# A change to a kernel

A Trainium2 kernel in Tile. Each change is traced through the code before it is run; then its result is given, and at the end why.

## The inputs

From the reference program:

~~~python
D_MODEL = 1024
BATCH = 1
SEQ = 256
DEPTH = 1
EPS = 1e-6
ROPE_THETA = 500000.0
ROPE_FRACTION = 4
ROT_HEAD_DIM = 64
ROPE_DIM = ROT_HEAD_DIM // ROPE_FRACTION
Q_BLOCK = 128
MAX_POS_OFFSET = 2048
DA_HEADS = 4
DA_QK_DIM = 64
DA_V_DIM = 2 * DA_QK_DIM
DA_WIDTH = DA_HEADS * DA_V_DIM
DS_HEADS = 8
DS_KV_HEADS = 2
DS_HEAD_DIM = 64
DS_WIDTH = DS_HEADS * DS_HEAD_DIM
IDX_HEADS = 8
IDX_DIM = 64
TOPK_MAX = 256
MEM_TOKENS = 256
MEM_HEADS = 4
MEM_HEAD_DIM = 128
MEM_WIDTH = MEM_HEADS * MEM_HEAD_DIM
PEER_HEADS = 8
PEER_N_KEYS = 128
PEER_N_EXPERTS = PEER_N_KEYS * PEER_N_KEYS
PEER_QUERY_DIM = 128
PEER_HALF = PEER_QUERY_DIM // 2
PEER_TOPK = 16
PEER_CHUNK = 128
DA_Q_COLS = DA_HEADS * 2 * DA_QK_DIM
DA_K_COLS = DA_HEADS * 2 * DA_QK_DIM
DA_V_COLS = DA_WIDTH
DS_Q_COLS = DS_WIDTH
DS_K_COLS = DS_KV_HEADS * DS_HEAD_DIM
DS_V_COLS = DS_KV_HEADS * DS_HEAD_DIM
IX_Q_COLS = IDX_HEADS * IDX_DIM
IX_K_COLS = IDX_DIM
IX_W_COLS = IDX_HEADS
GATE_COLS = 2 * D_MODEL
def setup_inputs(seed=0):
    out = dict(first_inputs(seed))
    for name, value in second_inputs(seed + 1).items():
        if name != "x":
            out[name + "_2"] = value
    return out
def setup_inputs(seed=0):
    import zlib
    import numpy as np
    out = dict(_drawn_inputs(seed))
    spreads = {}
    factors = {'da_subln_g': 3.205,
     'gate_bias': 5.436,
     'norm_mem_g': 8.0,
     'mem_kv_norm_g': 6.952,
     'norm_ffn_g': 2.803,
     'ffn_conv_b_2': 8.0,
     'ple_gate_norm_2': 5.828,
     'rw_a0_2': 4.268,
     'rw_k_k_2': 3.586,
     'rw_k_a_2': 2.727,
     'rw_ln_w_2': 3.106,
     'rw_ln_b_2': 8.0,
     'mla_q_norm_2': 8.0,
     'mla_kv_norm_2': 4.988}
    for name, (base, spread) in spreads.items():
        noise = np.random.default_rng([zlib.crc32(name.encode()), seed]).standard_normal(out[name].shape)
        drawn = base * np.exp(spread * noise) if base else spread * noise
        out[name] = __import__('jax').numpy.asarray(drawn.astype(out[name].dtype))
    for name, factor in factors.items():
        out[name] = (out[name] * factor).astype(out[name].dtype)
    return out
~~~

## The kernel

This version passes the check below. Parts that the changes do not touch are left out, as marked.

~~~python
import math
from contextlib import ExitStack
import numpy as np
import concourse.bacc as bacc
import concourse.bass as bass
import concourse.tile as tile
from concourse import mybir
from concourse._compat import with_exitstack
from concourse.bass_utils import run_bass_kernel_spmd
from concourse.masks import make_identity
F32 = mybir.dt.float32
F32R = mybir.dt.float32r
I32 = mybir.dt.int32
U32 = mybir.dt.uint32
AF = mybir.ActivationFunctionType
OP = mybir.AluOpType
AX = mybir.AxisListType.X
PSUM = bass.MemoryType.PSUM
S = 256
D = 1024
EPS = 1e-6
NEG = -1e30
BIGNEG = -3e38
TWO_PI = 2.0 * math.pi
C1 = 6.28125
C2 = float(np.float32(np.floor((TWO_PI - C1) * 2.0**21) / 2.0**21))
C3 = float(np.float32(TWO_PI - C1 - C2))
PI_SAFE = 3.1415925
# ... lines 29 to 35 stand in the diff
PROJ_W = [512, 512, 512, 512, 392, 512, 512, 512, 512, 512]
COLS = {}
NCOL = 0
for _n, _w in (
    ("norm_mix", 8), ("norm_mem", 8), ("mem_kv", 8), ("norm_ffn", 8), ("subln", 1),
    ("attn0", 8), ("attn1", 8), ("ffn0", 8), ("ffn1", 8), ("pg0", 8), ("pg1", 8),
    ("q_norm", 3), ("kv_norm", 2),
    ("mu", 12), ("mu_wa", 1), ("mu_g", 2), ("w0", 4), ("a0", 4), ("k_k", 4), ("k_a", 4), ("r_k", 4),
    ("cw0", 66), ("cw1", 66), ("cb0", 22), ("cb1", 22),
):
    COLS[_n] = (NCOL, _w)
    NCOL += _w
def blocks(w, kpc, widths):
    k, n = w.shape
    assert sum(widths) == n and k % (128 * kpc) == 0
    out = []
    o = 0
    for wd in widths:
        for c in range(k // (128 * kpc)):
            b = w[c * kpc * 128:(c + 1) * kpc * 128, o:o + wd]
            out.append(b.reshape(kpc, 128, wd).transpose(1, 0, 2).reshape(-1))
        o += wd
    return np.ascontiguousarray(np.concatenate(out))
def blocks_m(w, mt, mper):
    k, n = w.shape
    nk, nm = k // 128, n // mt
    assert k % 128 == 0 and n % mt == 0 and nm % mper == 0
    b = w.reshape(nk, 128, nm // mper, mper, mt).transpose(2, 1, 3, 0, 4)
    return np.ascontiguousarray(b.reshape(-1))
def percol(v):
    v = np.asarray(v).reshape(-1)
    return v.reshape(-1, 128).T
def pad_col(v, n=128):
    o = np.zeros((n, 1), np.float32)
    o[:len(v), 0] = v
    return o
def pack(i):
    f = {}
    f["x"] = i["x"][0]
    f["mem"] = i["mem"][0]
    f["pos"] = np.ascontiguousarray(np.stack([i["positions"][0], i["positions_2"][0]], 0).reshape(2, 2, 128).transpose(2, 0, 1).reshape(128, 4))
    w = i["w_in"][0]
    dsq = w[:, 1536:2048].reshape(D, 2, 4, 64).transpose(0, 2, 1, 3).reshape(D, 512)
    ixk = w[:, 2816:2880]
    w = np.concatenate([
        w[:, 0:512], w[:, 512:1024], dsq, w[:, 2304:2816],
        w[:, 2048:2176], ixk, ixk, w[:, 2176:2304], w[:, 2880:2888],
        w[:, 1024:1536], w[:, 2888:4936],
    ], 1)
    f["w_in"] = blocks(w, 4, PROJ_W)
    f["w_ba"] = blocks(i["w_branch_a"][0], 4, [512, 512])
    wb = i["w_branch_b"][0].reshape(2, 4, 64, D).transpose(1, 0, 2, 3).reshape(512, D)
    f["w_bb"] = blocks(wb, 4, [512, 512])
    f["w_out"] = blocks(i["w_out"][0], 4, [512, 512])
    f["w_mq"] = blocks_m(i["w_mem_q"][0], 128, 2)
    f["w_mk"] = blocks_m(i["w_mem_kv"][0][:, :512], 128, 2)
    f["w_mv"] = blocks(i["w_mem_kv"][0][:, 512:], 4, [512])
    f["w_mo"] = blocks(i["w_mem_o"][0], 4, [512, 512])
    f["w_pq"] = blocks_m(i["peer_w_q"][0], 128, 2)
    f["subk"] = np.ascontiguousarray(i["peer_sub_keys"][0].transpose(1, 3, 0, 2).reshape(128, 1024))
    f["u"] = np.ascontiguousarray(i["peer_u"][0].reshape(64, 2, 128, 8, 128).transpose(0, 4, 1, 3, 2).reshape(64, 128, 2048))
    f["v"] = np.ascontiguousarray(i["peer_v"][0].reshape(64, 2, 128, 1024).transpose(0, 2, 1, 3).reshape(64, 128, 2048))
    h = i["hyb_w_in_2"][0]
    f["w_hq"] = blocks_m(h[:, 0:1024], 128, 2)
    f["w_hv"] = blocks(h[:, 1024:1536], 4, [512])
    f["w_hr"] = blocks_m(h[:, 1536:3072], 128, 2)
    f["w_hl"] = blocks_m(h[:, 3072:3200], 128, 1)
    f["w_hg"] = blocks_m(h[:, 3200:3360], 80, 2)
# ... lines 104 to 149 left out
def block_kernel(ctx: ExitStack, tc: tile.TileContext, a: dict, out: bass.AP, start=0, stop=99):
    nc = tc.nc
    V, A, G, T = nc.vector, nc.scalar, nc.gpsimd, nc.tensor
    const = ctx.enter_context(tc.tile_pool(name="const", bufs=1))
    wraw = ctx.enter_context(tc.tile_pool(name="wraw", bufs=3))
    whi = ctx.enter_context(tc.tile_pool(name="whi", bufs=5))
    wlo = ctx.enter_context(tc.tile_pool(name="wlo", bufs=5))
    hT = ctx.enter_context(tc.tile_pool(name="hT", bufs=1))
    sm = ctx.enter_context(tc.tile_pool(name="sm", bufs=2))
    pa = ctx.enter_context(tc.tile_pool(name="pa", bufs=4, space=PSUM))
    pp = ctx.enter_context(tc.tile_pool(name="pp", bufs=4, space=PSUM))
    def pool(name, bufs):
        return tc.tile_pool(name=name, bufs=bufs, reuse_waits="tile")
    def acc(name="acc"):
        return pa.tile([128, 512], F32, name=name, tag="acc")
    def bank(name="bank"):
        return pp.tile([128, 512], F32, name=name, tag="bank")
# ... lines 167 to 186 left out
        V.tensor_scalar(out=v, in0=x, scalar1=mul, scalar2=add, op0=OP.mult, op1=OP.add)
        t = sm.tile([128, n], F32, name="rs_t", tag=f"rs_t{n}")
        V.tensor_scalar(out=t.bitcast(I32), in0=v.bitcast(I32), scalar1=1, scalar2=None, op0=OP.logical_shift_right)
        V.tensor_scalar(out=y.bitcast(I32), in0=t.bitcast(I32), scalar1=-1.0, scalar2=1597463007.0, op0=OP.mult, op1=OP.add)
        V.tensor_scalar(out=v, in0=v, scalar1=-0.5, scalar2=None, op0=OP.mult)
# ... lines 192 to 199 left out
    def plan_chunk(name, off, n, size, eng=None, pieces=None):
        for i in pieces if pieces is not None else range(-(-n // size)):
            where[name, off, i] = len(plan)
            plan.append((name, off, n, size, i, eng or V))
    def plan_a(name, kpc, widths, nk):
        off = 0
        for wd in widths:
            for _ in range(nk // kpc):
                plan_chunk(name, off, kpc * wd, (1024 // wd) * wd)
                off += 128 * kpc * wd
    def plan_b(name, nk, nm, mper, mt=128):
        sz = nk * mt
        for m0 in range(0, nm, mper):
            plan_chunk(name, m0 * 128 * sz, mper * sz, (1024 // sz) * sz)
# ... lines 214 to 229 left out
            hi = whi.tile([128, 1024], F32R, name="hi")
# ... lines 231 to 256 left out
        T.matmul(ps, l[0], r[0], start=first, stop=False)
        T.matmul(ps, l[0], r[1], start=False, stop=False)
        T.matmul(ps, l[1], r[0], start=False, stop=last)
    def lin_a(name, kpc, widths, xT, nk, cons):
        get = xT if callable(xT) else (lambda k: (xT[0][:, k, :], xT[1][:, k, :]))
        off = 0
        n0 = 0
        for wd in widths:
# ... lines 265 to 275 left out
            for t in range(2):
                cons(t, n0, wd, ps[t])
            n0 += wd
# ... lines 279 to 290 left out
    def split(ps, hi, lo, scale=None):
# ... lines 292 to 299 left out
        hi = p.tile([128, nk, 256], F32R, name=name + "h", tag=f"Th{nk}")
# ... lines 301 to 329 left out
    def add_resid(t, n0, wd, ps):
        V.tensor_tensor(out=xr[:, t, n0:n0 + wd], in0=xr[:, t, n0:n0 + wd], in1=ps[:, :wd], op=OP.add)
# ... lines 332 to 334 left out
        V.tensor_scalar(out=k, in0=ang, scalar1=1.0 / TWO_PI, scalar2=shift, op0=OP.mult, op1=OP.add)
# ... lines 336 to 339 left out
        V.scalar_tensor_tensor(out=r, in0=k, scalar=-C1, in1=ang, op0=OP.mult, op1=OP.add)
        V.scalar_tensor_tensor(out=r, in0=k, scalar=-C2, in1=r, op0=OP.mult, op1=OP.add)
        V.scalar_tensor_tensor(out=r, in0=k, scalar=-C3, in1=r, op0=OP.mult, op1=OP.add)
        if shift:
            V.tensor_scalar(out=r, in0=r, scalar1=shift * TWO_PI, scalar2=None, op0=OP.add)
        V.tensor_scalar(out=r, in0=r, scalar1=PI_SAFE, scalar2=-PI_SAFE, op0=OP.min, op1=OP.max)
        A.activation(out=dst, in_=r, func=AF.Sin)
# ... lines 347 to 370 left out
        A.activation(out=e_out, in_=sc[:, :nk], func=AF.Exp, scale=-1.0, bias=mx, accum_out=sums)
    def transpose_p(pool, p0, p1, name="pT"):
        ps = bank("pspt")
        T.transpose(ps[:, 0:128], p0, ident)
# ... lines 375 to 377 left out
        A.copy(out=pT, in_=ps[:, :384])
        return pT
    def stage_mix():
        with ExitStack() as es:
            p1 = es.enter_context(tc.tile_pool(name="mx1", bufs=1))
            p2 = es.enter_context(tc.tile_pool(name="mx2", bufs=2))
            p4 = es.enter_context(tc.tile_pool(name="mx4", bufs=3))
# ... lines 385 to 405 left out
            def cons(t, n0, wd, ps):
                ci = n0 // 512 if n0 < 2048 else (4 if n0 == 2048 else 5 + (n0 - 2440) // 512)
                if ci <= 4:
# ... lines 409 to 411 left out
                    A.copy(out=q[:, :nh * 64], in_=ps[:, :nh * 64])
                    if ci == 4:
                        A.copy(out=dsv[:, t, :], in_=ps[:, 256:384])
                        A.copy(out=ixw[:, t, :], in_=ps[:, 384:392])
# ... lines 416 to 428 left out
                elif ci == 5:
                    A.copy(out=dav[:, t, :], in_=ps)
# ... lines 431 to 496 left out
            for j in range(4):
                pso = acc("ob")
                for r in range(2):
                    pv = []
                    for t in range(2):
# ... lines 502 to 505 left out
                        e = p4.tile([128, 256], F32, name="es", tag="em")
                        sums = sm.tile([128, 1], F32, name="dss", tag="dss")
                        causal_softmax(p4, ps[:, :nk], nk, selb[:, t, :nk], 0.125, e[:, :nk], sums)
                        rs = sm.tile([128, 1], F32, name="dsr", tag="dsr")
                        V.reciprocal(out=rs, in_=sums)
                        pn = p4.tile([128, 256], F32, name="pn", tag="at")
                        V.tensor_scalar(out=pn[:, :nk], in0=e[:, :nk], scalar1=rs, scalar2=None, op0=OP.mult)
                        pv.append(pn)
                    pT = transpose_p(p2, pv[0][:, :128], pv[1])
                    o = pso[r * 64:(r + 1) * 64, 0:256]
                    T.matmul(o, dsv[:, 0, r * 64:(r + 1) * 64], pT[:, 0:256], start=True, stop=False)
                    T.matmul(o[:, 128:256], dsv[:, 1, r * 64:(r + 1) * 64], pT[:, 256:384], start=False, stop=True)
                split(pso[:, 0:256], obT[0][:, j, :], obT[1][:, j, :])
            mix = p1.tile([128, 2, D], F32, name="mix", tag="xs")
            def cons_a(t, n0, wd, ps):
                V.tensor_tensor(out=mix[:, t, n0:n0 + wd], in0=sg[:, t, n0:n0 + wd], in1=ps, op=OP.mult)
            def cons_b(t, n0, wd, ps):
                tmp = p4.tile([128, 512], F32, name="mixt", tag="qtok")
                V.tensor_tensor(out=tmp, in0=sg[:, t, D + n0:D + n0 + wd], in1=ps, op=OP.mult)
                G.tensor_tensor(out=mix[:, t, n0:n0 + wd], in0=mix[:, t, n0:n0 + wd], in1=tmp, op=OP.add)
            lin_a("w_ba", 4, [512, 512], oaT, 4, cons_a)
            lin_a("w_bb", 4, [512, 512], obT, 4, cons_b)
            mT = transpose_split(mix, 8, "mT")
            lin_a("w_out", 4, [512, 512], mT, 8, add_resid)
    def stage_mem():
        with ExitStack() as es:
            p1 = es.enter_context(tc.tile_pool(name="me1", bufs=1))
            p2 = es.enter_context(tc.tile_pool(name="me2", bufs=2))
            mem = p1.tile([128, 2, D], F32, name="mem")
            nc.sync.dma_start(mem, a["mem"].rearrange("(t p) d -> p t d", p=128))
            mT = norm_T(mem, "mem_kv", p1, "memT")
            kT = p1.tile([128, 4, 256], F32, name="mkT")
            def cons_k(m0, mc, ps):
                A.copy(out=kT[:, m0:m0 + mc, :].rearrange("p m n -> p (m n)"), in_=ps)
            lin_b("w_mk", 8, 4, 2, mT, cons_k)
            mv = p1.tile([128, 2, 512], F32, name="mv")
            def cons_v(t, n0, wd, ps):
                A.copy(out=mv[:, t, :], in_=ps)
            lin_a("w_mv", 4, [512], mT, 8, cons_v)
            xT = norm_T(xr, "norm_mem", p1, "xmT")
            qT = p1.tile([128, 4, 256], F32, name="mqT")
            def cons_q(m0, mc, ps):
                A.copy(out=qT[:, m0:m0 + mc, :].rearrange("p m n -> p (m n)"), in_=ps)
            lin_b("w_mq", 8, 4, 2, xT, cons_q)
            oT = (p1.tile([128, 4, 256], F32R, name="moTh"), p1.tile([128, 4, 256], F32R, name="moTl"))
            for h in range(4):
                pst = [bank("psmt") for _ in range(1)][0]
                for t in range(2):
                    ps = bank("psm")
                    T.matmul(ps[:, :256], qT[:, h, t * 128:(t + 1) * 128], kT[:, h, :], start=True, stop=True)
                    e = p2.tile([128, 256], F32, name="me", tag="me")
                    sums = sm.tile([128, 1], F32, name="mes", tag="dss")
                    causal_softmax(p2, ps[:, :256], 256, None, 128.0 ** -0.5, e, sums)
                    rs = sm.tile([128, 1], F32, name="mer", tag="dsr")
                    V.reciprocal(out=rs, in_=sums)
                    pn = p2.tile([128, 256], F32, name="mpn", tag="mpn")
                    V.tensor_scalar(out=pn, in0=e, scalar1=rs, scalar2=None, op0=OP.mult)
                    for b in range(2):
                        o = b * 256 + t * 128
                        T.transpose(pst[:, o:o + 128], pn[:, b * 128:(b + 1) * 128], ident)
                pT = p2.tile([128, 512], F32, name="mpT", tag="mpT")
                A.copy(out=pT, in_=pst)
                pso = acc("mo")
                for b in range(2):
                    T.matmul(pso[:, :256], mv[:, b, h * 128:(h + 1) * 128], pT[:, b * 256:(b + 1) * 256], start=b == 0, stop=b == 1)
                split(pso[:, :256], oT[0][:, h, :], oT[1][:, h, :])
            lin_a("w_mo", 4, [512, 512], oT, 4, add_resid)
    def stage_peer():
        BF = mybir.dt.bfloat16
# ... lines 575 to 583 stand in the diff
            iof = p0.tile([128, 128], F32, name="iof")
            G.iota(iof, pattern=[[1, 128]], base=0, channel_multiplier=0, allow_small_or_imprecise_dtypes=True)
            io2 = p0.tile([128, 128, 2], BF, name="io2")
            V.tensor_copy(io2, iof.unsqueeze(2).to_broadcast([128, 128, 2]))
            gl = {}
            def up(ip):
                uw = weights("u", ip * 128 * 2048)
                ps = bank("psa")
                for m in range(2):
# ... lines 593 to 599 stand in the diff
                p1 = es2.enter_context(pool("pe1", 1))
                p2 = es2.enter_context(pool("pe2", 2))
                xT = norm_T(xr, "norm_ffn", p1, "xpT")
                sk = p1.tile([128, 8, 128], F32, name="sk")
                nc.sync.dma_start(sk, a["subk"].rearrange("p (h k) -> p h k", h=8))
                ia = p1.tile([128, 16, 16], BF, name="ia")
                V.tensor_copy(ia, iof[:, 0:16].unsqueeze(2).to_broadcast([128, 16, 16]))
                qT = p1.tile([128, 8, 256], F32, name="pqT")
                def cons_q(m0, mc, ps):
                    A.copy(out=qT[:, m0:m0 + mc, :].rearrange("p m n -> p (m n)"), in_=ps)
                lin_b("w_pq", 8, 8, 2, xT, cons_q)
                scs = []
                for t in range(2):
                    sc = p1.tile([128, 2, 8, 128], F32, name=f"psc{t}")
                    scs.append(sc)
                    for b in range(2):
                        ps = [bank("pssc") for _ in range(2)]
                        for hh in range(4):
                            h = 4 * b + hh
                            for c in range(2):
                                T.matmul(ps[c][:, hh * 128:(hh + 1) * 128], qT[c * 64:(c + 1) * 64, h, t * 128:(t + 1) * 128],
# ... lines 621 to 628 stand in the diff
                    iu = p1.tile([128, 2, 8, 16], U32, name="iu", tag="iu")
                    def top16(val, idx, src):
                        V.max(out=val[:, 0:8], in_=src)
                        V.max_index(out=idx[:, 0:8], in_max=val[:, 0:8], in_values=src)
                        V.match_replace(out=src, in_to_replace=val[:, 0:8], in_values=src, imm_value=BIGNEG)
                        V.max(out=val[:, 8:16], in_=src)
                        V.max_index(out=idx[:, 8:16], in_max=val[:, 8:16], in_values=src)
                    for h in range(8):
                        for c in range(2):
                            top16(st[:, c, h, :], iu[:, c, h, :], sc[:, c, h, :])
                    ib = p1.tile([128, 2, 8, 16], BF, name="ib", tag="ib")
                    V.tensor_copy(ib, iu)
                    cand = p1.tile([128, 8, 80], F32, name="cand", tag="cand")
                    s0, s1 = st[:, 0], st[:, 1]
                    V.tensor_tensor(out=cand[:, :, 0:16], in0=s1, in1=s0[:, :, 0:1].to_broadcast([128, 8, 16]), op=OP.add)
                    V.tensor_tensor(out=cand[:, :, 16:72].rearrange("p h (a b) -> p h a b", b=8),
                                    in0=s1[:, :, 0:8].unsqueeze(2).to_broadcast([128, 8, 7, 8]),
                                    in1=s0[:, :, 1:8].unsqueeze(3).to_broadcast([128, 8, 7, 8]), op=OP.add)
                    V.tensor_tensor(out=cand[:, :, 72:80], in0=s0[:, :, 8:16], in1=s1[:, :, 0:1].to_broadcast([128, 8, 8]), op=OP.add)
                    best = p1.tile([128, 8, 16], F32, name="best", tag="best")
                    pu = p1.tile([128, 8, 16], U32, name="pu", tag="pu")
                    for h in range(8):
                        top16(best[:, h, :], pu[:, h, :], cand[:, h, :])
                    tu = p1.tile([128, 2, 128], U32, name="tu", tag="tu")
                    pf = pu.rearrange("p h s -> p (h s)")
                    V.tensor_scalar(out=tu[:, 0], in0=pf, scalar1=3, scalar2=None, op0=OP.logical_shift_right)
                    V.tensor_scalar(out=tu[:, 1], in0=pf, scalar1=7, scalar2=None, op0=OP.bitwise_and)
                    tb = p1.tile([128, 2, 128], BF, name="tb", tag="tb")
                    V.tensor_copy(tb, tu)
                    ab = p1.tile([128, 2, 128], BF, name="ab", tag="ab")
                    fc = p1.tile([128, 2, 128], BF, name="fc", tag="fc")
                    V.scalar_tensor_tensor(out=fc[:, 0], in0=tb[:, 0], scalar=9.0, in1=tb[:, 1], op0=OP.is_equal, op1=OP.mult)
                    V.tensor_scalar(out=fc[:, 1], in0=tb[:, 0], scalar1=1.0, scalar2=8.0, op0=OP.is_equal, op1=OP.mult)
                    V.tensor_scalar(out=ab[:, 0], in0=tb[:, 0], scalar1=-1.0, scalar2=0.0, op0=OP.add, op1=OP.max)
                    V.tensor_tensor(out=ab[:, 0], in0=ab[:, 0], in1=fc[:, 0], op=OP.add)
                    V.tensor_tensor(out=ab[:, 1], in0=tb[:, 1], in1=fc[:, 0], op=OP.subtract)
                    V.tensor_tensor(out=ab[:, 1], in0=ab[:, 1], in1=fc[:, 1], op=OP.add)
                    IJ = p1.tile([128, 3, 8, 16], F32, name="IJ", tag="IJ")
                    for c in range(2):
                        rp_ = p2.tile([128, 8, 16, 16], BF, name="irep", tag="irep")
                        A.copy(out=rp_, in_=ib[:, c].unsqueeze(3).to_broadcast([128, 8, 16, 16]))
                        eq = p2.tile([128, 8, 16, 16], BF, name="eq", tag="eq")
                        V.tensor_tensor(out=eq, in0=ab[:, c].rearrange("p (h s) -> p h s", s=16).unsqueeze(2).to_broadcast([128, 8, 16, 16]),
                                        in1=ia.unsqueeze(1).to_broadcast([128, 8, 16, 16]), op=OP.is_equal)
                        V.tensor_tensor(out=eq, in0=eq, in1=rp_, op=OP.mult)
                        for w in (8, 4, 2):
                            V.tensor_tensor(out=eq[:, :, 0:w], in0=eq[:, :, 0:w], in1=eq[:, :, w:2 * w], op=OP.add)
                        V.tensor_tensor(out=IJ[:, c], in0=eq[:, :, 0], in1=eq[:, :, 1], op=OP.add)
                    gd = p1.tile([128, 8, 16], F32, name="gd", tag="gd")
                    V.tensor_tensor(out=gd, in0=best, in1=best[:, :, 0:1].to_broadcast([128, 8, 16]), op=OP.subtract)
                    A.activation(out=gd, in_=gd, func=AF.Exp)
                    gs = sm.tile([128, 8], F32, name="gs", tag="gs")
                    V.tensor_reduce(out=gs, in_=gd, axis=AX, op=OP.add)
                    V.reciprocal(out=gs, in_=gs)
                    V.tensor_tensor(out=IJ[:, 2], in0=gd, in1=gs.unsqueeze(2).to_broadcast([128, 8, 16]), op=OP.mult)
                    ps = bank("psij")
                    for c in range(3):
                        T.transpose(ps[:, c * 128:(c + 1) * 128], IJ[:, c].rearrange("p h s -> p (h s)"), ident)
                    ts = slice(t * 128, (t + 1) * 128)
                    V.tensor_copy(IT[:, ts], ps[:, 0:128])
                    V.tensor_copy(JT[:, ts], ps[:, 128:256])
                    gf = p1.tile([128, 128], F32, name="gf", tag="gf")
                    V.tensor_copy(gf, ps[:, 256:384])
                    for c in range(3):
# ... lines 693 to 704 stand in the diff
                V.tensor_tensor(out=oj, in0=pair(JT).to_broadcast([128, nb, 128, 2]), in1=io2.unsqueeze(1).to_broadcast([128, nb, 128, 2]), op=OP.is_equal)
                ei = oh.tile([128, nb, QI, 2], BF, name="ei", tag="ei")
                V.tensor_tensor(out=ei, in0=pair(IT).to_broadcast([128, nb, QI, 2]), in1=io2[:, q * QI:(q + 1) * QI, :].unsqueeze(1).to_broadcast([128, nb, QI, 2]), op=OP.is_equal)
                og = oh.tile([128, 3, nb, QI, 2], BF, name="og", tag="og")
                for c in range(3):
                    V.tensor_tensor(out=og[:, c], in0=ei, in1=pair(gT[c]).to_broadcast([128, nb, QI, 2]), op=OP.mult)
                ps = bank("psg")
# ... lines 712 to 718 stand in the diff
                if ip + LEAD < NP:
# ... lines 720 to 729 stand in the diff
                V.tensor_tensor(out=glo, in0=g, in1=gh.bitcast(F32), op=OP.subtract)
                for m in range(2):
                    for t in range(2):
                        ts = slice(t * 128, (t + 1) * 128)
                        for hf in range(2):
                            mm3(po[2 * t + hf], (gh[:, m, ts], glo[:, m, ts]), vw(m * 1024 + hf * 512, 512),
                                ip == 0 and m == 0, ip == NP - 1 and m == 1)
            for t in range(2):
                for hf in range(2):
                    add_resid(t, hf * 512, 512, po[2 * t + hf])
    def stage_final1():
        with tc.tile_pool(name="fn1", bufs=1) as p1:
            gb = bcast(p1, a["final1"], D, "f1b")
            r = rms_scale(lambda t: xr[:, t, :], D, 2, p1)
            for t in range(2):
                V.scalar_tensor_tensor(out=xr[:, t, :], in0=xr[:, t, :], scalar=r[:, t:t + 1], in1=gb, op0=OP.mult, op1=OP.mult)
    def stage_hyb():
        with ExitStack() as es:
            per = es.enter_context(tc.tile_pool(name="hper", bufs=1))
            esB = ExitStack()
            sbp = esB.enter_context(tc.tile_pool(name="hsb", bufs=1))
            esA = ExitStack()
            ps1 = esA.enter_context(tc.tile_pool(name="hs1", bufs=1))
            ps2 = esA.enter_context(tc.tile_pool(name="hs2", bufs=2))
            xT = norm_T(xr, "attn0", ps1, "xhT")
            msk = {}
            def mask(name, pattern_fill):
                m = per.tile([128, 128], F32, name="mk_" + name)
                msk[name] = m
                pattern_fill(m)
                return m
            def block_mask(m, bs):
                V.memset(m, 1.0)
                v = m.rearrange("p (c s) -> p c s", s=bs)
                G.affine_select(out=v, in_=v, pattern=[[-bs, 128 // bs], [0, bs]], compare_op=OP.is_ge, fill=0.0, base=0, channel_multiplier=1)
                G.affine_select(out=v, in_=v, pattern=[[bs, 128 // bs], [0, bs]], compare_op=OP.is_ge, fill=0.0, base=bs - 1, channel_multiplier=-1)
            for bs in (8, 16, 32):
                mask(f"b{bs}", lambda m, bs=bs: block_mask(m, bs))
            upS = mask("upS", lambda m: (V.memset(m, 1.0), G.affine_select(out=m, in_=m, pattern=[[1, 128]], compare_op=OP.is_gt, fill=0.0, base=0, channel_multiplier=-1)))
            upI = mask("upI", lambda m: (V.memset(m, 1.0), G.affine_select(out=m, in_=m, pattern=[[1, 128]], compare_op=OP.is_ge, fill=0.0, base=0, channel_multiplier=-1)))
            loS = mask("loS", lambda m: (V.memset(m, 1.0), G.affine_select(out=m, in_=m, pattern=[[-1, 128]], compare_op=OP.is_gt, fill=0.0, base=0, channel_multiplier=1)))
            def mul_mask(name, x, y, sgn=1.0, sub=None):
                m = per.tile([128, 128], F32, name="mk_" + name)
                if sub is None:
                    V.scalar_tensor_tensor(out=m, in0=msk[x], scalar=sgn, in1=msk[y], op0=OP.mult, op1=OP.mult)
                else:
                    V.tensor_tensor(out=m, in0=msk[x], in1=msk[sub], op=OP.subtract)
                    V.scalar_tensor_tensor(out=m, in0=m, scalar=sgn, in1=msk[y], op0=OP.mult, op1=OP.mult)
                msk[name] = m
            mul_mask("n8", "b8", "loS", -1.0)
            mul_mask("n8T", "b8", "upS", -1.0)
            mul_mask("a16T", "b16", "upS", 1.0, sub="b8")
            mul_mask("a32T", "b32", "upS", 1.0, sub="b16")
            mul_mask("s32T", "b32", "upS", 1.0)
            mul_mask("i32T", "b32", "upI", 1.0)
            qkT = sbp.tile([128, 8, 256], F32, name="sqkT")
            def cons_qk(m0, mc, ps):
                dst = qkT[:, m0:m0 + mc, :].rearrange("p m n -> p (m n)")
                if m0 < 4:
                    A.activation(out=dst, in_=ps, func=AF.Copy, scale=0.125)
                else:
                    A.copy(out=dst, in_=ps)
            lin_b("w_hq", 8, 8, 2, xT, cons_qk)
            sv = sbp.tile([128, 2, 512], F32, name="sv")
            def cons_sv(t, n0, wd, ps):
                A.copy(out=sv[:, t, :], in_=ps)
            lin_a("w_hv", 4, [512], xT, 8, cons_sv)
# ... lines 797 to 799 left out
            def shift_mix(ps, m, rows, mucol, dst):
                pf = ps2.tile([128, 257], F32, name="pf", tag="pf")
                V.memset(pf[:, 0:1], 0.0)
                A.copy(out=pf[:rows, 1:257], in_=ps)
# ... lines 804 to 833 left out
            for t in range(2):
# ... lines 835 to 837 left out
                A.copy(out=gv[:, t, :], in_=ps)
# ... lines 839 to 889 left out
            ip = ps1.tile([128, 4, 256], F32, name="ip", tag="nrmT")
            V.reciprocal(out=ip, in_=cum.rearrange("p m c s -> p m (c s)"))
            V.tensor_tensor(out=bet, in0=bet, in1=ip, op=OP.mult)
            V.tensor_tensor(out=kti, in0=kT, in1=ip, op=OP.mult)
            vtk = per.tile([128, 2, 512], F32, name="vtk")
            def to_tok(src, dst):
                for t in range(2):
# ... lines 897 to 899 left out
                    A.copy(out=dst[:, t, :], in_=ps)
# ... lines 901 to 903 left out
            with ExitStack() as es3:
                m1 = es3.enter_context(tc.tile_pool(name="hb1", bufs=1))
                m2 = es3.enter_context(tc.tile_pool(name="hb2", bufs=3))
# ... lines 907 to 918 left out
                for j in range(4):
                    pso = acc("sbo")
                    for r_ in range(2):
# ... lines 922 to 927 left out
                        A.copy(out=z, in_=ps[:, 0:384])
# ... lines 929 to 947 left out
            ps1 = es.enter_context(tc.tile_pool(name="hs3", bufs=1))
# ... lines 949 to 962 left out
            with ExitStack() as es3:
                m1 = es3.enter_context(tc.tile_pool(name="hm1", bufs=1))
                mr = es3.enter_context(tc.tile_pool(name="hmr", bufs=8))
# ... lines 966 to 975 left out
                def ev_copy(dst):
                    def f(ps, g):
                        A.copy(out=dst[:, 4 * g:4 * g + 4, :], in_=ps)
# ... lines 979 to 983 left out
                for t in range(2):
# ... lines 985 to 1030 left out
                    for g in range(2):
# ... lines 1032 to 1035 left out
                        A.copy(out=RH[:, 4 * g:4 * g + 4, 0:64], in_=ps[:, 0:256].rearrange("p (j n) -> p j n", n=64))
# ... lines 1037 to 1054 left out
                    A.copy(out=Yi[:, t, :], in_=ps)
            with ExitStack() as es3:
                m1 = es3.enter_context(tc.tile_pool(name="hc1", bufs=1))
                m2 = es3.enter_context(tc.tile_pool(name="hc2", bufs=1))
# ... lines 1059 to 1062 left out
                for c in range(8):
# ... lines 1064 to 1077 left out
                    A.copy(out=NN[:, c].rearrange("p j n -> p (j n)"), in_=ps[:, 256:512])
# ... lines 1079 to 1131 left out
    def stage_glu(l):
        with ExitStack() as es:
            p1 = es.enter_context(tc.tile_pool(name=f"gl1_{l}", bufs=1))
            p3 = es.enter_context(tc.tile_pool(name=f"gl3_{l}", bufs=3))
            xT = norm_T(xr, f"ffn{l}", p1, "xgT")
            po = [acc("go") for _ in range(4)]
            def up(f):
                w = weights(f"w_f{l}", f * 128 * 2048)
                ps = bank("psf")
                for m in range(2):
                    for k in range(8):
                        mm3(ps[:, m * 256:(m + 1) * 256], w((m * 8 + k) * 128, 128),
                            (xT[0][:, k, :], xT[1][:, k, :]), k == 0, k == 7)
                g = p3.tile([128, 258], F32, name="g", tag="g")
                G.memset(g[:, 0:2], 0.0)
                A.copy(out=g[:, 2:258], in_=ps[:, 0:256])
                c = p3.tile([128, 256], F32, name="c", tag="c")
                V.tensor_scalar(out=c, in0=g[:, 2:258], scalar1=col(f"cw{l}", 44 + f), scalar2=col(f"cb{l}", f), op0=OP.mult, op1=OP.add)
                V.scalar_tensor_tensor(out=c, in0=g[:, 1:257], scalar=col(f"cw{l}", 22 + f), in1=c, op0=OP.mult, op1=OP.add)
                V.scalar_tensor_tensor(out=c, in0=g[:, 0:256], scalar=col(f"cw{l}", f), in1=c, op0=OP.mult, op1=OP.add)
                A.activation(out=c, in_=c, func=AF.Gelu)
                V.tensor_tensor(out=c, in0=c, in1=ps[:, 256:512], op=OP.mult)
                ch = p3.tile([128, 256], F32R, name="ch", tag="ch")
                A.activation(out=ch, in_=c, func=AF.Copy)
                cl = p3.tile([128, 256], F32R, name="cl", tag="cl")
                V.tensor_tensor(out=cl, in0=c, in1=ch.bitcast(F32), op=OP.subtract)
                return ch, cl
# ... lines 1159 to 1165 left out
            nxt = up(0)
            for f in range(22):
                cur = nxt
                if f < 21:
                    nxt = up(f + 1)
# ... lines 1171 to 1174 left out
    def stage_ple(l):
        with ExitStack() as es:
            p1 = es.enter_context(tc.tile_pool(name=f"pl1_{l}", bufs=1))
            p3 = es.enter_context(tc.tile_pool(name=f"pl3_{l}", bufs=2))
# ... lines 1179 to 1185 left out
            def cons_e(t, n0, wd, ps):
                A.copy(out=e[:, t, n0:n0 + wd], in_=ps)
# ... lines 1188 to 1192 left out
            def cons_g(t, n0, wd, ps):
                s = p3.tile([128, 512], F32, name="sgm", tag="sgm")
                A.activation(out=s, in_=ps, func=AF.Sigmoid)
                V.tensor_tensor(out=s, in0=s, in1=e[:, t, n0:n0 + wd], op=OP.mult)
                V.tensor_tensor(out=xr[:, t, n0:n0 + wd], in0=xr[:, t, n0:n0 + wd], in1=s, op=OP.add)
            lin_a(f"w_pg{l}", 4, [512, 512], xT, 8, cons_g)
    def stage_mla():
        with ExitStack() as es:
            p1 = es.enter_context(tc.tile_pool(name="ml1", bufs=1))
            p2 = es.enter_context(tc.tile_pool(name="ml2", bufs=2))
            p4 = es.enter_context(tc.tile_pool(name="ml4", bufs=4))
# ... lines 1204 to 1215 left out
            def cons_c(t, n0, wd, ps):
                if n0 == 0:
                    A.copy(out=cc[:, t, 0:384], in_=ps[:, 0:384])
                    return
                A.copy(out=cc[:, t, 384:640], in_=ps[:, 0:256])
                kr = p4.tile([128, 32], F32, name="kr", tag="kr")
                A.copy(out=kr, in_=ps[:, 256:288])
# ... lines 1223 to 1242 left out
            qr = p1.tile([128, 4, 256], F32, name="qr")
            def cons_q(m0, mc, ps):
                if m0 < 8:
                    A.copy(out=qn[:, m0:m0 + mc, :].rearrange("p m n -> p (m n)"), in_=ps)
                elif m0 < 12:
                    V.tensor_tensor(out=qr[:, m0 - 8:m0 - 8 + mc, :], in0=ps.rearrange("p (m n) -> p m n", n=256), in1=ct.unsqueeze(1).to_broadcast([128, mc, 256]), op=OP.mult)
                else:
                    tmp = p2.tile([128, 2, 256], F32, name="qrs", tag="qrs")
                    V.tensor_tensor(out=tmp, in0=ps.rearrange("p (m n) -> p m n", n=256), in1=stn.unsqueeze(1).to_broadcast([128, mc, 256]), op=OP.mult)
                    V.tensor_tensor(out=qr[:, m0 - 12:m0 - 12 + mc, :], in0=qr[:, m0 - 12:m0 - 12 + mc, :], in1=tmp, op=OP.add)
            lin_b("w_uq", 3, 16, 4, cqT, cons_q)
            kn = p1.tile([128, 8, 256], F32, name="kn")
            def cons_k(m0, mc, ps):
                A.copy(out=kn[:, m0:m0 + mc, :].rearrange("p m n -> p (m n)"), in_=ps)
            lin_b("w_uk", 2, 8, 8, ckT, cons_k)
            vv = p1.tile([128, 2, D], F32, name="vv")
            def cons_v(t, n0, wd, ps):
                A.copy(out=vv[:, t, n0:n0 + wd], in_=ps)
            lin_a("w_uv", 2, [512, 512], ckT, 2, cons_v)
            oT = (p1.tile([128, 8, 256], F32R, name="loTh"), p1.tile([128, 8, 256], F32R, name="loTl"))
            scale = 1.0 / math.sqrt(96.0)
            for j in range(8):
                pso = acc("mlo")
                for r_ in range(2):
                    h = 2 * j + r_
                    hs = slice(r_ * 64, (r_ + 1) * 64)
                    rs_ = slice(32 * (h % 4), 32 * (h % 4) + 32)
                    pv = []
                    for t in range(2):
                        nk = 128 * (t + 1)
                        ts = slice(t * 128, (t + 1) * 128)
                        ps = bank("psl")
                        T.matmul(ps[:, :nk], qn[hs, j, ts], kn[hs, j, :nk], start=True, stop=False)
                        T.matmul(ps[:, :nk], qr[rs_, h // 4, ts], krT[rs_, :nk], start=False, stop=True, tile_position=(32 * (h % 4), 0))
                        e = p4.tile([128, 256], F32, name="le", tag="em")
                        sums = sm.tile([128, 1], F32, name="lss", tag="dss")
                        causal_softmax(p4, ps[:, :nk], nk, causal[:, 128:256] if t == 0 else causal, scale, e[:, :nk], sums)
                        rr = sm.tile([128, 1], F32, name="lsr", tag="dsr")
                        V.reciprocal(out=rr, in_=sums)
                        pn = p4.tile([128, 256], F32, name="lpn", tag="at")
                        V.tensor_scalar(out=pn[:, :nk], in0=e[:, :nk], scalar1=rr, scalar2=None, op0=OP.mult)
                        pv.append(pn)
                    pT = transpose_p(p2, pv[0][:, :128], pv[1])
                    o = pso[hs, 0:256]
                    T.matmul(o, vv[:, 0, h * 64:(h + 1) * 64], pT[:, 0:256], start=True, stop=False)
                    T.matmul(o[:, 128:256], vv[:, 1, h * 64:(h + 1) * 64], pT[:, 256:384], start=False, stop=True)
                split(pso[:, 0:256], oT[0][:, j, :], oT[1][:, j, :])
            lin_a("w_mlo", 4, [512, 512], oT, 8, add_resid)
    def stage_final2():
        with tc.tile_pool(name="fn2", bufs=1) as p1:
            gb = bcast(p1, a["final2"], D, "f2b")
            r = rms_scale(lambda t: xr[:, t, :], D, 2, p1)
            for t in range(2):
                V.scalar_tensor_tensor(out=xr[:, t, :], in0=xr[:, t, :], scalar=r[:, t:t + 1], in1=gb, op0=OP.mult, op1=OP.mult)
    W2 = [512, 512]
    def plan_mix():
        plan_a("w_in", 4, PROJ_W, 8)
        plan_a("w_ba", 4, W2, 4)
        plan_a("w_bb", 4, W2, 4)
        plan_a("w_out", 4, W2, 8)
    def plan_mem():
        plan_b("w_mk", 8, 4, 2)
        plan_a("w_mv", 4, [512], 8)
        plan_b("w_mq", 8, 4, 2)
        plan_a("w_mo", 4, W2, 4)
    def plan_peer():
        plan_b("w_pq", 8, 8, 2)
        for ip in range(LEAD):
            plan_chunk("u", ip * 128 * 2048, 2048, 1024, G)
        for ip in range(64):
            if ip + LEAD < 64:
                plan_chunk("u", (ip + LEAD) * 128 * 2048, 2048, 1024)
            plan_chunk("v", ip * 128 * 2048, 2048, 1024)
    def plan_hyb():
        plan_b("w_hq", 8, 8, 2)
        plan_a("w_hv", 4, [512], 8)
        plan_b("w_hr", 8, 12, 2)
        plan_b("w_hl", 8, 1, 1)
        plan_b("w_hg", 8, 2, 2, 80)
        plan_a("w_ho", 4, W2, 8)
    def plan_glu(l):
        plan_chunk(f"w_f{l}", 0, 2048, 1024)
        for f in range(22):
            if f < 21:
                plan_chunk(f"w_f{l}", (f + 1) * 128 * 2048, 2048, 1024)
            plan_chunk(f"w_fo{l}", (f // 2) * 128 * 2048, 2048, 1024, pieces=[f % 2])
    def plan_ple(l):
        plan_a(f"w_pp{l}", 2, W2, 2)
        plan_a(f"w_pg{l}", 4, W2, 8)
    def plan_mla():
        plan_a("w_md", 4, [384, 288], 8)
        plan_b("w_uq", 3, 16, 4)
        plan_b("w_uk", 2, 8, 8)
        plan_a("w_uv", 2, W2, 2)
        plan_a("w_mlo", 4, W2, 8)
    stages = [
        (stage_mix, plan_mix), (stage_mem, plan_mem), (stage_peer, plan_peer), (stage_final1, None), (stage_hyb, plan_hyb),
        (lambda: stage_glu(0), lambda: plan_glu(0)), (lambda: stage_ple(0), lambda: plan_ple(0)), (stage_mla, plan_mla),
        (lambda: stage_glu(1), lambda: plan_glu(1)), (lambda: stage_ple(1), lambda: plan_ple(1)), (stage_final2, None),
    ]
    for _, p in stages[start:stop]:
        if p:
            p()
    plan_close()
    load_ahead()
    for s, _ in stages[start:stop]:
        s()
    nc.sync.dma_start(out.rearrange("(t p) d -> p t d", p=128), xr)
def kernel(**inputs):
    i = {k: np.asarray(v) for k, v in inputs.items()}
    f = pack(i)
    nc = bacc.Bacc("TRN2", target_bir_lowering=False, num_devices=1)
    aps = {}
    feed = {}
    for k, v in f.items():
        aps[k] = nc.dram_tensor(f"in_{k}_dram", v.shape, mybir.dt.from_np(v.dtype), kind="ExternalInput").ap()
        feed[f"in_{k}_dram"] = v
    out = nc.dram_tensor("out_0_dram", (S, D), F32, kind="ExternalOutput").ap()
    with tile.TileContext(nc) as tc:
        block_kernel(tc, aps, out)
    nc.finalize()
    res = run_bass_kernel_spmd(nc, [feed], core_ids=[0])
    return res.results[0]["out_0_dram"].reshape(1, S, D)
~~~

## The check

Each version is built for the chip and then run in the instruction-level simulator with its race detector on. The run must end, and the outputs must be finite and agree with the reference within bounds. A version can fail by a data race, a semaphore race, a deadlock, NaN or inf, wrong values, a read of memory that it has not written, or a refusal by the build. The simulator fills memory that was never written with NaN and refuses most reads of bytes that still belong to an earlier tile. Tile gives a tile its slot at its first write; tiles of one tag take their slots in the order in which the code first writes them, while other ready work may be reordered; a deadlock over slots is found when the kernel is built.

## Change 1, to the kernel above

~~~diff
--- before.py
+++ after.py
@@ -29,7 +29,8 @@
 NQ = 4
 RAWS = 3
 AHEAD = 3
-LEAD = 9
+LEAD = 18
+EARLY = 10
 QI = 128 // NQ
 INV1 = (np.float32(500000.0) ** (-(np.arange(8, dtype=np.float32) * np.float32(2.0)) / np.float32(16))).astype(np.float32)
 INV2 = (np.float32(10000.0) ** (-np.arange(16, dtype=np.float32) / np.float32(16))).astype(np.float32)
@@ -575,9 +576,8 @@
         NP, NB = 64, 16
         with ExitStack() as es:
             p0 = es.enter_context(pool("pe0", 1))
-            gelu_p = es.enter_context(pool("pegl", LEAD + 2))
-            oh = es.enter_context(pool("peo", 2))
-            ge = es.enter_context(pool("pee", 2))
+            gelu_p = es.enter_context(pool("pegl", LEAD - EARLY))
+            gates = [None, p0.tile([128, QI, 256], F32, name="gate1")]
             IT = p0.tile([128, 256], BF, name="IT")
             JT = p0.tile([128, 256], BF, name="JT")
             gT = [p0.tile([128, 256], BF, name=f"gT{c}") for c in range(3)]
@@ -593,7 +593,10 @@
                     for k in range(8):
                         mm3(ps[:, m * 256:(m + 1) * 256], uw((m * 8 + k) * 128, 128),
                             (xT[0][:, k, :], xT[1][:, k, :]), k == 0, k == 7)
-                g = gelu_p.tile([128, 2, 256], F32, name="gl", tag="gl")
+                if ip < EARLY:
+                    g = gates[1][:, 2 * ip:2 * ip + 2, :]
+                else:
+                    g = gelu_p.tile([128, 2, 256], F32, name="gl", tag="gl")
                 A.activation(out=g.rearrange("p m n -> p (m n)"), in_=ps, func=AF.Gelu)
                 gl[ip] = g
             with ExitStack() as es2:
@@ -621,8 +624,6 @@
                                          sk[c * 64:(c + 1) * 64, h, :], start=True, stop=True)
                         for c in range(2):
                             A.copy(out=sc[:, c, 4 * b:4 * b + 4, :].rearrange("p h k -> p (h k)"), in_=ps[c])
-                for ip in range(LEAD):
-                    up(ip)
                 for t in range(2):
                     sc = scs[t]
                     st = p1.tile([128, 2, 8, 16], F32, name="st", tag="st")
@@ -693,12 +694,14 @@
                         V.tensor_copy(gT[c][:, ts], gf)
                         if c < 2:
                             V.tensor_tensor(out=gf, in0=gf, in1=gT[c][:, ts], op=OP.subtract)
-            gp = es.enter_context(pool("peg", 2))
+                for ip in range(LEAD):
+                    up(ip)
+            oh = es.enter_context(pool("peo", 2))
+            ge = es.enter_context(pool("pee", 2))
+            gp = es.enter_context(pool("peg", 1))
+            gates[0] = gp.tile([128, QI, 256], F32, name="gate0")
             po = [acc("po") for _ in range(4)]
-            gate = {}
             def build(q, n0):
-                if n0 == 0:
-                    gate[q] = gp.tile([128, QI, 256], F32, name="gate", tag="gate")
                 nb = NB // 2
                 pair = lambda x: x[:, n0:n0 + NB].rearrange("p (b r) -> p b r", r=2).unsqueeze(2)
                 oj = oh.tile([128, nb, 128, 2], BF, name="oj", tag="oj")
@@ -712,7 +715,7 @@
                 for n in range(NB):
                     for c in range(3):
                         T.matmul(ps[:, n * QI:(n + 1) * QI], oj[:, n // 2, :, n % 2], og[:, c, n // 2, :, n % 2], start=c == 0, stop=c == 2)
-                A.copy(out=gate[q][:, :, n0:n0 + NB].rearrange("p i n -> p n i"), in_=ps.rearrange("p (n i) -> p n i", i=QI))
+                A.copy(out=gates[q % 2][:, :, n0:n0 + NB].rearrange("p i n -> p n i"), in_=ps.rearrange("p (n i) -> p n i", i=QI))
             for n0 in range(0, 256, NB):
                 build(0, n0)
             for ip in range(NP):
@@ -720,10 +723,13 @@
                     up(ip + LEAD)
                 q, i0 = divmod(2 * ip, QI)
                 if q + 1 < NQ:
-                    build(q + 1, (i0 // 2) * NB)
+                    f0 = EARLY if q == 0 else 0
+                    b0, b1 = (max(0, x - f0) * 16 // (16 - f0) for x in (i0 // 2, i0 // 2 + 1))
+                    for b in range(b0, b1):
+                        build(q + 1, b * NB)
                 vw = weights("v", ip * 128 * 2048)
                 g = gl.pop(ip)
-                V.tensor_tensor(out=g, in0=g, in1=gate[q][:, i0:i0 + 2, :], op=OP.mult)
+                V.tensor_tensor(out=g, in0=g, in1=gates[q % 2][:, i0:i0 + 2, :], op=OP.mult)
                 gh = ge.tile([128, 2, 256], F32R, name="gh", tag="gh")
                 A.activation(out=gh, in_=g, func=AF.Copy)
                 glo = ge.tile([128, 2, 256], F32R, name="glo", tag="glo")
~~~

### Trace

1. Hunks in order.
 - Constants: `LEAD` goes from 9 to 18 and `EARLY = 10` is new.
 - Pools: `gelu_p` goes from `LEAD + 2` = 11 slots to `LEAD - EARLY` = 8. `oh` and `ge` leave this place, and `gates[1]`, [128, 32, 256] F32, appears in `p0`.
 - `up`: for `ip < EARLY` the Gelu result goes to rows 2ip, 2ip+1 of `gates[1]`; otherwise to a `gl` tile.
 - The prelude `for ip in range(LEAD): up(ip)` moves from before the top-16 loop to after it, still inside `es2`.
 - `oh`, `ge` and `gp` (now 1 buffer, holding `gates[0]`) open after `es2`.
 - `build` writes `gates[q % 2]`.
 - The main loop spreads the `build(q + 1, ...)` calls differently when q is 0, and the multiply reads `gates[q % 2]`.

2. Early storage. Does `gates[1]` hold ten results? ip = 0 uses rows 0:2, ip = 5 rows 10:12, ip = 9 rows 18:20, all inside 32 rows. Each slice is 2 x 256 contiguous floats, so `g.rearrange("p m n -> p (m n)")` is a 512-column view matching `ps`. ScalarE reads PSUM and writes SBUF F32, which is legal. Closed.

3. Overwrite of the early results. Could `build(1, ...)` write `gates[1]` before ip = 9 is consumed? With f0 = 10, ip = 0 gives b0 = b1 = 0, and ip = 9 gives 0 for both bounds. Then ip = 10 builds 0..1, 11 builds 2..4, 12 builds 5..7, 13 builds 8..9, 14 builds 10..12, 15 builds 13..15. That is 16 blocks, each once. The copy into `gates[1]` is traced after the multiply, `gh` and `glo` of ip = 9, so the tracked write-after-read covers it. Closed by `max(0, x - f0)`.

4. Later quarters. At ip = 16, q = 1 and f0 = 0: b0 = 0, b1 = 1, block 0 of q = 2 goes into `gates[0]`, whose last reader was ip = 15. At ip = 31 block 15 is built. q = 2 reads `gates[0]` while `gates[1]` is refilled for q = 3; at q = 3 there is no build. The indices are right, and `gates[0]` is filled for q = 0 by the sixteen `build(0, n0)` calls before the loop.

5. Weight order. The plan lists `w_pq`, then u0..u17 (`range(LEAD)`), then u18, v0, u19, v1 and so on. The code asks for `w_pq` in `lin_b`, then u0..u17 in the moved prelude, then `up(ip + LEAD)` before `weights("v", ...)`. The order agrees, including the tail where `ip + LEAD < 64` guards both. Closed.

6. Space. During `es2`: gates[1] adds 32 KiB per partition and `gelu_p` falls from 22 to 16 KiB. `oh` held 2 x (oj 4 + ei 1 + og 3) = 16 KiB and `ge` 2 x 4 = 8 KiB, both now opened later. The net is +32 - 6 - 24 = +2 KiB. After `es2` the net is +32 - 6 - 32 = -6 KiB. The total cannot be formed, since persistent tiles stand in left-out lines; the growth is small.

7. Slot count of `gl`. How many `gl` tiles are live at once? The prelude makes ip = 0..17; 0..9 live in `gates[1]`, and 10..17 take all 8 slots. At loop trip 0, `up(0 + 18)` runs before `gl.pop(0)`, and ip = 18 needs a ninth `gl` slot. Consuming ip = 0 frees nothing in `gelu_p`, because its result is in `gates[1]`. The first slot comes back when g(10) has been read by its multiply, `gh` and `glo`, in trip 10. By trip 9 the code has asked for ip = 10..27, which is 18 tiles, and from trip 10 on for 19. The former code held 10 live (ip..ip+9) in 11 slots, so the old count exceeded its need and the new one falls short.

8. Can reordering save it? Only the Gelu of ip = 18 waits at first; trips 0, 1, 2 may proceed past it. So the question is whether trip 10's readers of g(10) can run with Gelu(18) pending. The Gelu of 18 is also the reader that releases `ps = bank("psa")`. That tag has 4 slots. The matmuls of up(18), up(19), up(20) and up(21) fill four banks, none of which can be evacuated, because 19 and later must take `gl` slots after 18. No `psg` comes between them, since trips 0 to 9 build nothing. up(22), traced in trip 4, then finds no bank.

9. What that blocks. `whi` has `bufs=5`, and its tiles are first written in plan order: u22 (2 pieces of 1024), v4 (2), u23 (2), v5 (2), u24 (2), ... The u22 pieces stay held, as their matmuls have no bank. v4 can be used and freed; u23 then holds two more. One slot remains: the two v5 pieces can pass through it in turn, then the first u24 piece takes it for good. The second piece of u24 has no slot, and v6 and everything later stand behind it.

10. Does g(10) need a late weight? Its multiply needs only `gates[0]`, already complete. Its release also needs `gh` and `glo` of trip 10. These use `ge` with 2 slots per tag, so gh(10) needs gh(8) released. gh(8) is released by the `mm3` calls of trip 8 into `po`, which read `vw` of v8. v8 lies behind u24 in the ring of step 9. So: Gelu(18) waits for g(10), g(10) for gh(8), gh(8) for v8, v8 for slots held by u22 to u24, u22 for a bank held by psa(18..21), and those for Gelu(18). The cycle is closed.

11. Remaining places. `gates[q % 2]` in both uses takes q from 0 to 3, so indices 0 and 1 exist. `oh` and `ge` are first used in `build` and the loop, after their new opening. `po` takes the four `acc` slots, separate from the `bank` pool, so it gives no extra room. `xT` used by `up` after `es2` was also read there before; where its tiles live is in left-out lines, and nothing about them changed.

12. Weighing. The overwrite of the early results, the riskiest-looking new access, is closed in step 3. The cycle of steps 7 to 10 follows from printed counts: 8 `gl` slots against 9 wanted before any can be returned, with 4 banks and 5 weight slots too few to reach trip 10. It holds on every schedule that keeps each tag's first-write order. It would show when the kernel is built. A shortage of space from the 2 KiB growth is the only earlier rival, and nothing printed shows it. The forecast is a slot deadlock.

Verdict before the run: it deadlocks (chance of passing: 3 in 100).

### Result

The version deadlocked.

~~~text
DeadlockException: Deadlock detected!
Tile pf_14272 (needed by I-14273, InstMemset from kernel.py::808) is waiting for a slot of tag 'pf' (without tag= or offset=, a tile's tag is its name) of pool 'hs2' (bufs=2); all of that tag's slots are held by pf_14201, pf_14207.
Tile gl_5653 (needed by I-5654, InstActivation from kernel.py::600) is waiting for a slot of tag 'gl' (without tag= or offset=, a tile's tag is its name) of pool 'pegl' (bufs=8); all of that tag's slots are held by gl_4221, gl_4282, gl_4343, gl_4404, gl_4465, gl_4526, gl_4587, gl_4648.
Tile oj_6871 (needed by I-6872, InstTensorTensor from kernel.py::708) is waiting for a slot of tag 'oj' (without tag= or offset=, a tile's tag is its name) of pool 'peo' (bufs=2); all of that tag's slots are held by oj_6655, oj_6713.
Tile og_6875 (needed by I-6876, InstTensorTensor from kernel.py::713) is waiting for a slot of tag 'og' (without tag= or offset=, a tile's tag is its name) of pool 'peo' (bufs=2); all of that tag's slots are held by og_6659, og_6717.
Tile ei_6989 (needed by I-6990, InstTensorTensor from kernel.py::710) is waiting for a slot of tag 'ei' (without tag= or offset=, a tile's tag is its name) of pool 'peo' (bufs=2); all of that tag's slots are held by ei_6873, ei_6931.
Tile psa_5994 (needed by I-6001, InstMatmult from kernel.py::258) is waiting for a slot of tag 'bank' of pool 'pp' (bufs=4); all of that tag's slots are held by psa_5594, psa_5694, psa_5794, psa_5894.
Tile hi_6160 (needed by I-6161, InstActivation from kernel.py::232) is waiting for a slot of tag 'hi' (without tag= or offset=, a tile's tag is its name) of pool 'whi' (bufs=5); all of that tag's slots are held by hi_5925, hi_5960, hi_6025, hi_6060, hi_6125.
Tile gh_6456 (needed by I-6457, InstActivation from kernel.py::734) is waiting for a slot of tag 'gh' (without tag= or offset=, a tile's tag is its name) of pool 'pee' (bufs=2); all of that tag's slots are held by gh_6256, gh_6356.
[cut]
~~~

## Trying a fix

Steps 7 to 10 found it: gl_5653 (ip 18) wants a ninth slot of 'pegl' (bufs=8), psa_5994 wants a fifth bank, and hi_6160 and gh_6456 wait behind them. A repair must stop new `gl` requests until tile 10 is consumed, in code and plan alike; more slots cost space.

~~~diff
--- before.py
+++ after.py
@@ -720,6 +720,6 @@
                 build(0, n0)
             for ip in range(NP):
-                if ip + LEAD < NP:
-                    up(ip + LEAD)
+                if ip >= EARLY and ip + LEAD - EARLY < NP:
+                    up(ip + LEAD - EARLY)
                 q, i0 = divmod(2 * ip, QI)
                 if q + 1 < NQ:
@@ -1317,6 +1317,6 @@
             plan_chunk("u", ip * 128 * 2048, 2048, 1024, G)
         for ip in range(64):
-            if ip + LEAD < 64:
-                plan_chunk("u", (ip + LEAD) * 128 * 2048, 2048, 1024)
+            if ip >= EARLY and ip + LEAD - EARLY < 64:
+                plan_chunk("u", (ip + LEAD - EARLY) * 128 * 2048, 2048, 1024)
             plan_chunk("v", ip * 128 * 2048, 2048, 1024)
     def plan_hyb():
~~~

Trips 0 to 9 consume `gates[1]` without new requests. Trip 10 asks for 18 while 10 to 17 hold eight slots; its Gelu waits in one bank, its weights are freed, and the multiply, `gh` and `glo` of trip 10 let g(10) go. Trips 10 to 55 cover 18 to 63 once, and the plan matches. Space stays as in the failing version; the rest looks sound. Chance of passing: 85 in 100.

The patched version passed the check.

The run confirms that the patch cures the fault for the check; the patched version was not run on a chip. Both edits ran together. The cause's stop "until tile 10 is consumed" is too strict: trip 10 calls `up(18)` before `gl.pop(10)`, and that one waiting Gelu holds nothing g(10) needs. Given up are the run-ahead of 18 in the loop, now 8, and any `up` beside trips 0 to 9.

## Why change 1 failed

The deciding rule is Tile's: same-tag tiles are first written in code order, and each waits for a released slot when none is free. Before the change, `gelu_p` had `LEAD + 2` = 11 slots for 10 live results, and each trip returned a slot of that same pool from trip 0 on. The change broke that tie, because trips 0 to 9 consume `gates[1]` and return no `gl` slot.

On a chip. The build stops while the instructions are being ordered, so no program exists and nothing reaches a chip.

The trace in hindsight. The forecast was right. Step 7 decided it, and steps 8 to 10 closed the cycle; those steps hold. The message shows the stall at gh(8), held up by gh(6) and gh(7); step 10 went one link further along the same chain. Step 6's total and step 11's place of `xT` rested on left-out lines. The patched version keeps the pools and the place of `xT`, and its pass settles both doubts for the check.

To carry over. When a lookahead grows or part of its results moves to other storage, count the tiles that each pool must hold between the first new request in the loop and the first release of one of its own slots. Then follow the blocked evacuation into the PSUM banks and the weight slots behind it.
